# A change to a kernel

A Trainium2 kernel in raw Bass. Each change is traced through the code before it is run; then its result is given, and at the end why.

## The inputs

From the reference program:

~~~python
D_MODEL = 1024
BATCH = 1
SEQ = 512
DEPTH = 2
DEC_BATCH = 8
DEC_SEQ = 8
PAST_LEN = 256
PAGE_SIZE = 128
D_MIX = D_MODEL
D_A = D_MIX // 2
H_A = 8
DH_A = D_A // H_A
CHUNK = 128
D_B = D_MIX - D_A
H_B = 4
DV = D_B // H_B
DK = DV // 2
D_QK = H_B * 2 * DK
D_IN = 2 * D_A + 2 * D_QK + D_B
Q_BLOCK = 128
ATTN_SCALE = DK ** -0.5
NEG_INF = -1e30
N_GROUPS = 4
E_PER = 4
N_EXP = N_GROUPS * E_PER
TOP_K = 2
D_E = 256
EPS = 1e-6
kernel_name = "hymba_chunkmlp_diffattn_hmoe_step"
_drawn_inputs = setup_inputs
def setup_inputs(seed: int = 0) -> dict:
    key = jax.random.key(seed)
    ks = jax.random.split(key, 26)
    n_pages = PAST_LEN // PAGE_SIZE
    n_used = DEC_BATCH * n_pages
    n_pool = n_used + n_used // 4
    f = jnp.float32
    nrm = lambda k, shape, s: jax.random.normal(k, shape, f) * s
    gain = lambda k, shape: 1.0 + 0.02 * jax.random.normal(k, shape, f)
    page_table = jax.random.permutation(ks[4], n_pool)[:n_used].reshape(DEC_BATCH, n_pages).astype(jnp.int32)
    return {
        "x_prompt": nrm(ks[0], (BATCH, SEQ, D_MODEL), 1.0),
        "x_sample": nrm(ks[1], (DEC_BATCH, DEC_SEQ, D_MODEL), 1.0),
        "cache_k": nrm(ks[2], (DEPTH, n_pool, PAGE_SIZE, H_B, 2 * DK), 1.0),
        "cache_v": nrm(ks[3], (DEPTH, n_pool, PAGE_SIZE, H_B, DV), 1.0),
        "page_table": page_table,
        "norm1_g": gain(ks[5], (DEPTH, D_MODEL)),
        "w_in": nrm(ks[6], (DEPTH, D_MODEL, D_IN), D_MODEL ** -0.5),
        "a_vnorm_g": gain(ks[7], (DEPTH, D_A)),
        "a_ws": nrm(ks[8], (DEPTH, H_A, CHUNK, CHUNK), CHUNK ** -0.5),
        "a_bs": 1.0 + nrm(ks[9], (DEPTH, H_A, CHUNK), 0.02),
        "qn_g": gain(ks[10], (DEPTH, DK)),
        "kn_g": gain(ks[11], (DEPTH, DK)),
        "lam_q1": nrm(ks[12], (DEPTH, DK), 0.1),
        "lam_k1": nrm(ks[13], (DEPTH, DK), 0.1),
        "lam_q2": nrm(ks[14], (DEPTH, DK), 0.1),
        "lam_k2": nrm(ks[15], (DEPTH, DK), 0.1),
        "b_onorm_g": gain(ks[16], (DEPTH, DV)),
        "w_out": nrm(ks[17], (DEPTH, D_MIX, D_MODEL), D_MIX ** -0.5),
        "norm2_g": gain(ks[18], (DEPTH, D_MODEL)),
        "router_g": nrm(ks[19], (DEPTH, D_MODEL, N_GROUPS), D_MODEL ** -0.5),
        "router_e": nrm(ks[20], (DEPTH, D_MODEL, N_EXP), D_MODEL ** -0.5),
        "w_gate": nrm(ks[21], (DEPTH, N_EXP, D_MODEL, D_E), D_MODEL ** -0.5),
        "w_up": nrm(ks[22], (DEPTH, N_EXP, D_MODEL, D_E), D_MODEL ** -0.5),
        "w_down": nrm(ks[23], (DEPTH, N_EXP, D_E, D_MODEL), D_E ** -0.5),
    }
def setup_inputs(seed=0):
    import zlib
    import numpy as np
    out = dict(_drawn_inputs(seed))
    spreads = {}
    factors = {'a_vnorm_g': 8.108, 'a_bs': 9.624, 'b_onorm_g': 2.966, 'norm2_g': 4.162}
    for name, (base, spread) in spreads.items():
        noise = np.random.default_rng([zlib.crc32(name.encode()), seed]).standard_normal(out[name].shape)
        drawn = base * np.exp(spread * noise) if base else spread * noise
        out[name] = __import__('jax').numpy.asarray(drawn.astype(out[name].dtype))
    for name, factor in factors.items():
        out[name] = (out[name] * factor).astype(out[name].dtype)
    return out
~~~

## The kernel

This version passes the check below. Parts that the changes do not touch are left out, as marked.

~~~python
import math
from contextlib import ExitStack, contextmanager
import numpy as np
import concourse.bass as bass
from concourse import mybir
ALU = mybir.AluOpType
ACT = mybir.ActivationFunctionType
AX = mybir.AxisListType
F32 = mybir.dt.float32
BF16 = mybir.dt.bfloat16
P = 128
L = 2
D = 1024
KD = D // P
# ... lines 15 to 17 left out
SEQ = (0, 1, 2, TP, TP - 1)
# ... lines 19 to 22 left out
DK, DV = 64, 128
# ... lines 24 to 26 left out
E, G, EG = 16, 4, 4
DE = 256
NR = G + E
EPS = 1e-6
SCALE = DK ** -0.5
W = 512
HALF = KD // 2
PIECE = HALF * W
# ... lines 35 to 40 left out
W_LAYER = N_DENSE + E * PER_EXPERT
EXTRA = 2 * (TP * P + NROW) // P - 1
EXTRA += EXTRA % 2
# ... lines 44 to 50 stand in the diff
for _n, _w in _PAR:
    PAR[_n] = slice(_at, _at + _w)
    _at += _w
# ... lines 54 to 60 left out
C_CLASS = slice(C_SLOTS.stop, C_SLOTS.stop + E * E)
C_TIE, C_BASE, C_CAP = (slice(C_CLASS.stop + i * E, C_CLASS.stop + (i + 1) * E) for i in range(3))
C_MAP0, C_MAP1 = slice(4 * P + 16, 4 * P + 17), slice(4 * P + 17, 4 * P + 18)
# ... lines 64 to 73 stand in the diff
B_ONES, B_BEFORE, B_FOLD = (slice((4 + PAIRS + i) * P, (5 + PAIRS + i) * P) for i in range(3))
NC16 = (7 + PAIRS) * P
class Count:
# ... lines 77 to 79 left out
    def __init__(self, sem, name, totals, start=0, answers=None):
        self.sem, self.name, self.totals = sem, name, totals
# ... lines 82 to 88 left out
    def inc(self, *label, by=1):
        self.local += by
        self.where[(Count.layer, *label)] = (self.local, tuple(n for n, _, _ in Count.loops))
        return self.sem, by
# ... lines 93 to 99 left out
    def at(self, *label, less=0):
        local, names = (self.answers or self).where.get((Count.layer, *label), (1 + less, ()))
        return self.sem, self.value(local - less + (self.begin if self.answers else 0), names)
# ... lines 103 to 109 left out
def only_if(eng, cond, body, arrivals=(), uncounted=(), otherwise=None):
    before = {c: c.local for c in Count.every}
    with eng.If(cond):
        body()
    after = {c: c.local for c in Count.every}
    with eng.Else():
# ... lines 116 to 121 left out
        for c in before:
            if after[c] != c.local and c not in uncounted:
                if c in arrivals:
                    eng.wait_ge(c.sem, c.now())
                eng.sem_inc(c.sem, after[c] - c.local)
# ... lines 127 to 143 left out
    before = {c: c.local for c in Count.every}
# ... lines 145 to 152 left out
def program(nc, totals, d):
    Count.loops, Count.every, Count.layer = [], [], 0
    with ExitStack() as ctx:
        def sb(name, shape, dt=F32):
            return ctx.enter_context(nc.sbuf_tensor(name, shape, dt))
        def count(name, start=0, answers=None):
            return Count(ctx.enter_context(nc.semaphore(name)), name, totals, start, answers)
        h_rows = nc.dram_tensor("h_rows", [TOK, D], F32).ap()
        y_rows = nc.dram_tensor("y_rows", [2 * TOK, D], F32).ap()
        x = sb("x", [P, NT, D])
        ring = sb("ring", [P, RING, PIECE])
        hT_cols = sb("hT", [P, KD * TOK])
        hT = hT_cols[:, :].rearrange("p (k t) -> p k t", k=KD)
# ... lines 166 to 169 left out
        cat_cols = sb("cat", [P, KD * TOK])
        catT = cat_cols[:, :].rearrange("p (k t) -> p k t", k=KD)
        qz = cat_cols[:, 4 * TOK:8 * TOK].rearrange("p (t n) -> p t n", t=NT)
        hn = sb("hn", [P, 2, D])
        qS = hn[:, 0, :].rearrange("p (b h r) -> p b h r", b=NB, h=H)
        aTs = hn[:, 1, 0:3 * 2 * P].rearrange("p (b j h r) -> p b j h r", b=2, j=3, h=H)
        kva = sb("kva", [P, NT, W])
        v = sb("v", [P, NT, W])
        qk = sb("qk", [P, 2 * H * TOK])
        qT, kT = (qk[:, i * H * TOK:(i + 1) * H * TOK].rearrange("p (h t) -> p h t", h=H) for i in range(2))
# ... lines 180 to 185 stand in the diff
        sqj = sb("sqj", [P, 2, W])
        tmp = sb("tmp", [P, W])
        o_sb = sb("o_sb", [P, 2, W])
        oS = sb("oS", [P, W])
        fold = sb("fold", [P, 64])
        c32 = sb("c32", [P, NC32])
        c16 = sb("c16", [P, NC16], BF16)
        st = sb("st", [P, 640])
        lg = sb("lg", [P, NT, 20])
        cmpA = cat_cols[:, 0:NT * NR * EG].rearrange("p (n j) -> p n j", j=EG)
        cmpB = cat_cols[:, 512:512 + NT * NR * EG].rearrange("p (n j) -> p n j", j=EG)
# ... lines 197 to 201 left out
        hsT = hT_cols[:, 2 * D:4 * D].rearrange("p (b k t) -> p b k t", b=2, k=KD)
# ... lines 203 to 206 left out
        rows_of = sb("rows_of", [P, NT, E, 4], BF16)
# ... lines 208 to 216 left out
        isca = sb("isca", [P, E + EXTRA], mybir.dt.uint32)
        icur = sb("icur", [P, 2, 2], mybir.dt.uint32)
        flags = sb("flags", [P, 16], mybir.dt.int32)
        half = sb("half", [P, 64])
        pages = sb("pages", [1, NB * PAGES], mybir.dt.int32)
# ... lines 222 to 233 left out
        full = {u: count(f"full_{u}") for u in FIRST}
        read = {u: count(f"read_{u}", 1, full[u]) for u in FIRST}
        def bank(u, k=0):
            return ps[:, FIRST[u] + k, :]
        landed = [count(f"landed_{s}") for s in range(BUFFERS)]
# ... lines 239 to 245 stand in the diff
        k_stored, va_stored, v_stored, stored = count("k_stored"), count("va_stored"), count("v_stored"), count("stored")
        act_s, dve_s, pool_s = count("act_s"), count("dve_s"), count("pool_s")
        dve_c, pool_c = count("dve_c"), count("pool_c")
        pool_passed = ctx.enter_context(nc.semaphore("pool_passed"))
        x_ready = count("x_ready", NT)
        h_stored = count("h_stored")
        hs_in = [count(f"hs_in{b}") for b in range(2)]
        hs_used = [count(f"hs_used{b}", 1) for b in range(2)]
        y_out = [count(f"y_out{b}") for b in range(2)]
        hs_inx = [count(f"hs_inx{b}") for b in range(2)]
        y_outx = [count(f"y_outx{b}") for b in range(2)]
        early_in, low_in, high_in = ([count(f"{n}_in{t}") for t in range(NT)] for n in ("early", "low", "high"))
# ... lines 258 to 268 stand in the diff
        def halves(n):
            parts = SLOTS[n]
            return [(slice(0, P) if len(parts) == 1 else (LOW, HIGH)[i], pos, first) for i, (pos, first) in enumerate(parts)]
        USES = []
        for n in range(NSLOT + 1):
            if n < NSLOT:
                USES += [((pos, hf), (n, hf)) for hf in range(2) for pos, _ in SLOTS[n]]
            if n >= 1:
                USES += [((pos, 2), (n - 1, 2)) for pos, _ in SLOTS[n - 1]]
# ... lines 278 to 318 left out
        def _(sp):
            for c in [*read.values(), piece_used, kc_used, vc_used, x_ready, *hs_used]:
                sp.sem_inc(c.sem, c.begin)
            def x_load(t):
                n = NROW if t == TP else P
# ... lines 324 to 329 stand in the diff
                    if l * PER_LAYER + freed_before(i) + CREDIT > 0:
                        sp.wait_ge(piece_used.sem, l * PER_LAYER + (freed_before(i) + CREDIT))
                    if i == 2 and l == 0:
                        for t in range(1, NT):
                            x_load(t)
                        sp.dma_start(c32[:, P:NC32], d["c32"][:, P:NC32]).then_inc(*c32_in.inc(by=16))
                        sp.dma_start(cat_cols[:, 0:NC16], d["c16"]).then_inc(*c16_in.inc(by=16))
                    elif i == 2:
                        Count.layer = l - 1
                        sp.wait_ge(*high_in[TP].at("high"))
                        Count.layer = l
                    if i == N_DENSE:
                        sp.wait_ge(*full["O"].at("o", TP - 1))
                        sp.wait_ge(*full[SO_AT[3]].at("so", 3))
                    if i == N_DENSE + 2:
                        sp.wait_ge(*k_stored.at("k"))
                        sp.wait_ge(*v_stored.at("v"))
                    at = l * W_LAYER + i
                    if i >= N_DENSE:
                        pos, part = LOADS[i - N_DENSE]
                        if pos >= STILL:
                            if pos not in expert_at:
                                if not expert_at:
                                    sp.wait_ge(*dve_s.at("order"))
# ... lines 354 to 357 left out
                    sp.dma_start(piece(i), d["w"][bass.DynSlice(at, 1), :, :].rearrange("a p n -> (a p) n")
                                 ).then_inc(*landed[SLOT[i]].inc("w", i, by=16))
                n_extra = extra_slots(sp, "sp")
                def load(key, b, number, q):
                    e = sp.value_load(flags[0:1, bass.DynSlice(number + 1, 1)] if key == "x" else flags[0:1, number + 1:number + 2], min_val=0, max_val=E - 1)
                    for j in range(PER_EXPERT):
                        i = EXTRA_AT[key] + b * PER_EXPERT + j
                        sp.wait_ge(piece_used.sem, l * PER_LAYER + q * (2 * PER_EXPERT) + (max(i - RING + 1, W_LAYER) + CREDIT))
                        sp.dma_start(piece(i),
                                     d["w"][bass.DynSlice(l * W_LAYER + e * PER_EXPERT + (N_DENSE + j), 1), :, :].rearrange("a p n -> (a p) n")
                                     ).then_inc(*landed[SLOT[i]].inc("w", i, by=16))
                extras(sp, n_extra, load, arrivals=landed)
            for t in range(NT):
                n = NROW if t == TP else P
                sp.wait_ge(x_ready.sem, L * NT + t + 1)
                sp.dma_start(d["ys"] if t == TP else d["yp"][t * P:(t + 1) * P, :], x[0:n, t, :]).then_inc(*stored.inc(by=16))
            sp.wait_ge(stored.sem, stored.now())
            sp.wait_ge(*v_stored.at("v"))
            sp.wait_ge(*va_stored.at("va"))
            sp.wait_ge(*k_stored.at("k"))
        @block.gpsimd
        def _(pool):
            nc.gpsimd.memset(half[:, :], -0.5).then_inc(*pool_c.inc())
            pool.dma_start(pages[:, :], d["pages"]).then_inc(*pages_in.inc(by=16))
            def wait(sem, value):
                pool.wait_ge(sem, value)
                pool.sem_inc(pool_passed, 1)
            def rsqrt(dst, src, n, size, label, at=slice(0, P)):
                wait(pool_c.sem, pool_c.now())
                nc.gpsimd.tensor_scalar(stat["ms"][at, 0:n], src, 1.0 / size, EPS, ALU.mult, ALU.add).then_inc(*pool_c.inc())
                wait(pool_c.sem, pool_c.now())
                nc.gpsimd.tensor_tensor(dst, stat["ms"][at, 0:n], half[at, 0:n], ALU.pow).then_inc(*pool_c.inc(*label))
            def cache_load(b, l, buffer, table, arrived, used, view):
                wait(used.sem, l * NB + (b + 1))
                for g in range(PAGES):
                    page = pool.value_load(pages[0:1, b * PAGES + g:b * PAGES + g + 1], min_val=0, max_val=NPOOL - 1)
                    pool.dma_start(buffer(b % 2, g), view(d[table][bass.DynSlice(l * NPOOL + page, 1)])).then_inc(*arrived[b % 2].inc("kv", b, by=16))
# ... lines 395 to 398 left out
            for l in layers():
# ... lines 400 to 403 left out
                pool.dma_start(par[:, :], d["par"][bass.DynSlice(l, 1), :, :].rearrange("a p n -> (a p) n")).then_inc(*par_in.inc("par", by=16))
                for t in range(NT):
                    wait(*act_s.at("ss1", t))
                    rsqrt(stat["rs"][:, t:t + 1], stat["ss"][:, t:t + 1], 1, D, ("rs1", t))
                    if t == 2:
                        pool.dma_start(ws[:, :, :], d["ws"][bass.DynSlice(l, 1), :, :, :].rearrange("a p h t -> (a p) h t")).then_inc(*ws_in.inc("ws", by=16))
                if l == 0:
                    wait(*dve_s.at("blank"))
                    for t in range(NT):
                        pool.dma_start(y_rows[TOK + t * P:TOK + (t + 1) * P, :], blank).then_inc(*blank_out.inc(by=16))
                    wait(pages_in.sem, 16)
                    wait(blank_out.sem, blank_out.now())
                if l:
                    wait(piece_used.sem, l * PER_LAYER + CREDIT)
# ... lines 418 to 424 left out
                pool.dma_start(d["kp"][bass.DynSlice(l, 1), :, :, :].rearrange("a t p n -> (a p) t n"), kva[:, 0:TP, :]).then_inc(*k_stored.inc(by=16))
                pool.dma_start(d["ks"][bass.DynSlice(l, 1), :, :].rearrange("a p n -> (a p) n"), kva[LOW, TP, :]).then_inc(*k_stored.inc("k", by=16))
                wait(*read["S1"].at("z", "v", TP - 1))
                wait(*read["S0"].at("z", "kv"))
                pool.dma_start(d["vp"][bass.DynSlice(l, 1), :, :, :].rearrange("a t p n -> (a p) t n"), v[:, 0:TP, :]).then_inc(*v_stored.inc(by=16))
                pool.dma_start(d["vs"][bass.DynSlice(l, 1), :, :].rearrange("a p n -> (a p) n"), v[HIGH, TP, :]).then_inc(*v_stored.inc("v", by=16))
# ... lines 431 to 447 left out
                pool.dma_start(d["cvs"][bass.DynSlice(l, 1), :, :].rearrange("a p n -> (a p) n"), kva[HIGH, TP, :]).then_inc(*va_stored.inc("va", by=16))
# ... lines 449 to 463 left out
                def gather(b, index, key, landed):
# ... lines 465 to 468 left out
                    pool.indirect_dma_start(hs[:, b, :], None, h_rows, bass.IndirectOffsetOnAxis(index, 0),
                                            bounds_check=TOK - 1, oob_is_err=False).then_inc(*landed.inc("hs", *key, by=16))
                def scatter(b, index, key, landed):
                    wait(*read["O"].at("down", *key))
                    rows = y_rows[0:TOK, :] if key[0] == "m" and key[1] >= LAST else y_rows
                    pool.indirect_dma_start(rows, bass.IndirectOffsetOnAxis(index, 0), y_sb[:, b, :], None,
                                            bounds_check=rows.shape[0] - 1, oob_is_err=False).then_inc(*landed.inc("y", *key, by=16))
                wait(*h_stored.at("h", SEQ[-1]))
                def gather_main(m):
                    wait(*dve_s.at("rows", min(g for g, es in enumerate(GROUPS) if m in es)))
# ... lines 479 to 481 left out
                for n in range(NSLOT):
                    if n + 3 < NSLOT:
                        gather_main(n + 3)
                    if n == NSLOT - 2:
                        wait(*dve_s.at("flags"))
                        wait(*dve_s.at("idx", len(GROUPS) - 1))
# ... lines 488 to 493 left out
                def move(key, b, number, q):
                    def rows_at(table, more, c):
                        if key == "e":
                            return table[:, number + E + more:number + E + more + 1]
                        nc.gpsimd.tensor_copy(icur[:, b, c:c + 1], table[:, bass.DynSlice(number + (E + more), 1)]).then_inc(*pool_c.inc())
                        wait(pool_c.sem, pool_c.now())
# ... lines 500 to 511 left out
        def _(pe):
# ... lines 513 to 523 left out
            def claim(u):
                pe.wait_ge(read[u].sem, full[u].now(1))
            def keep_busy(n):
                claim("J")
                for _ in range(n):
                    pe.matmul(bank("J")[:, 0:P], ident, ident)
# ... lines 530 to 544 left out
            pe.wait_ge(id_in.sem, 16)
            keep_busy(12)
            for l in layers():
                if l:
                    pe.wait_ge(x_ready.sem, l * NT + 1)
# ... lines 550 to 552 left out
                def rows(name, c):
                    for t in range(TP):
# ... lines 555 to 557 left out
                        else:
# ... lines 559 to 561 left out
                            for hf in range(2):
                                pe.wait_ge(*read[f"T{hf}"].at("h1", t, hf))
# ... lines 564 to 571 left out
                def sample_rows(name, low, high):
                    claim("S0")
                    if name == "kv":
                        for hf in range(2):
                            pe.wait_ge(*read[f"T{hf}"].at("h1", TP, hf))
# ... lines 577 to 635 left out
                pe.wait_ge(*dve_s.at("ws"))
# ... lines 637 to 763 left out
                def logits(t, halves=(0, 1)):
                    for hf in halves:
                        if hf == 0:
                            claim("O")
                        pe.wait_ge(*read[f"T{hf}"].at("x", t, hf))
# ... lines 769 to 772 left out
                def token_ranks(places):
                    claim("I")
                    for n in places:
                        pe.wait_ge(*dve_s.at("M", SEQ[min(n, NT - 1)]))
# ... lines 777 to 819 left out
                def index_rows(g):
                    pe.wait_ge(*dve_s.at("onehot", g))
                    claim("I")
                    for n, s in enumerate(GROUPS[g]):
                        for t in range(NT):
                            ends = n == len(GROUPS[g]) - 1 and t == NT - 1
                            if s >= E:
                                mm(bank("I")[:, n * 4:n * 4 + 4], onehot[:, s % 4, t, :], rows_ofx[:, s - E, t, :],
                                   start=(t == 0), stop=(t == NT - 1), inc=full["I"].inc("idx", g) if ends else None)
                                continue
                            for at, pos, _ in halves(s):
                                mm(bank("I")[at, n * 4:n * 4 + 4], onehot[:, s % 4, t, at], rows_of[:, t, pos, :],
                                   start=(t == 0), stop=(t == NT - 1), inc=full["I"].inc("idx", g) if ends and at.stop == P else None)
# ... lines 833 to 842 left out
                def up(b, key, hf, parts):
# ... lines 844 to 846 left out
                    pe.wait_ge(*read[f"T{hf}"].at("tr", *key, hf))
# ... lines 848 to 860 left out
                def down(b, key, parts):
# ... lines 862 to 865 left out
                    for c in range(2):
                        for f in range(2):
                            for at, i in parts:
                                mm(bank("O", c)[at, :], actT[:, b, f, at], piece(i)[:, f * D + c * W:f * D + (c + 1) * W], start=(f == 0), stop=(f == 1),
# ... lines 870 to 876 left out
                    claim("T0")
                    while pending:
                        mm(bank("T0")[:, 0:P], ident, ident, tr=True)
# ... lines 880 to 886 stand in the diff
                    if n < NSLOT:
                        up(b, ("m", n), 0, weights(n, 0))
                        free(len(FREED[n, 0]))
                    if n >= 1:
                        turn_act(1 - b, ("m", n - 1))
                    if n < NSLOT:
                        up(b, ("m", n), 1, weights(n, 1))
                        free(len(FREED[n, 1]))
                    if n in INDEX_AT:
                        index_rows(INDEX_AT[n])
                    if n + 1 < NSLOT:
# ... lines 898 to 903 left out
                def slot(key, b, number, q):
                    i = EXTRA_AT[key] + b * PER_EXPERT
                    pe.reg_add(gathered[b], gathered[b], 16)
                    turn_in(b, (key, b), (hs_inx[b].sem, pe.snap(gathered[b])))
                    for hf in range(2):
# ... lines 909 to 916 left out
        def _(act):
            def store_rows(t, scaled=False):
                if not scaled:
                    act.wait_ge(*dve_s.at("hn2", t))
                act.dma_start(h_rows[t * P:(t + 1) * P, :], hn2[:, t, :]).then_inc(*h_stored.inc("h", t, by=16))
# ... lines 922 to 925 left out
            act.wait_ge(pool_c.sem, 1)
            for l in layers():
                nc.scalar.activation(scratch["ss1"][:, 0:1], half[:, 0:1], ACT.Square).then_inc(*act_s.inc("table"))
                def square(stage, t, first=False):
                    if not first:
                        act.wait_ge(act_s.sem, act_s.now())
                    nc.scalar.activation(scratch[stage], x[:, t, :], ACT.Square, accum_out=stat["ss"][:, t:t + 1]).then_inc(*act_s.inc(stage, t))
                def square_first(t):
                    act.wait_ge(x_in[t].sem, 16)
                    act.wait_ge(x_ready.sem, l * NT + (t + 1))
# ... lines 936 to 965 left out
                nc.scalar.activation(o_sb[HIGH, 0, 0:W], kva[HIGH, TP, :], ACT.Square, accum_out=stat["ssa"][HIGH, TP:TP + 1]).then_inc(*act_s.inc("ssa", TP))
# ... lines 967 to 989 left out
                act.wait_ge(*par_in.at("par"))
                for t in range(NT):
                    act.wait_ge(*full[f"T{t % 2}"].at("qT", t))
                    n = NROW if t == TP else P
                    nc.scalar.mul(qT[:, :, t * P:t * P + n], bank(f"T{t % 2}").rearrange("p (h t) -> p h t", h=H)[:, :, 0:n], par[:, PAR["qn"]]).then_inc(*read[f"T{t % 2}"].inc("qT", t))
# ... lines 995 to 1046 left out
                act.wait_ge(*pool_c.at("rs2", TP - 1))
# ... lines 1048 to 1063 left out
                for n in range(NSLOT + 1):
# ... lines 1065 to 1068 left out
                    if LAST < n < NSLOT:
                        for b in range(2):
                            act.wait_ge(*y_out[b].at("y", "m", last_slot(b, LAST)))
                        for t in range(2 * (n - LAST) - 2, min(2 * (n - LAST), NT)):
                            rows = NROW if t == TP else P
                            act.dma_start(y_low[0:rows, t, :], y_rows[TOK + t * P:TOK + t * P + rows, :]).then_inc(*early_in[t].inc("early", by=16))
# ... lines 1075 to 1077 left out
                def slot(key, b, number, q):
# ... lines 1079 to 1082 left out
                    act.wait_ge(y_outx[b].sem, act.snap(scattered[b]))
                    act.sem_inc(passed["act"], 1)
                def high_load(t):
                    n = NROW if t == TP else P
                    act.dma_start(y_high[0:n, t, :], y_rows[t * P:t * P + n, :]).then_inc(*high_in[t].inc("high", by=16))
# ... lines 1088 to 1091 left out
                def load_again():
                    scattered_mains()
                    for t in range(NT + 2):
                        if t < NT:
                            n = NROW if t == TP else P
                            act.wait_ge(*dve_s.at("low", t))
                            act.dma_start(y_low[0:n, t, :], y_rows[TOK + t * P:TOK + t * P + n, :]).then_inc(*low_in[t].inc("low", by=16))
# ... lines 1099 to 1106 left out
        def _(dve):
            vec = nc.vector
            def link(ins):
                ins.then_inc(*dve_c.inc())
                dve.wait_ge(dve_c.sem, dve_c.now())
# ... lines 1112 to 1114 left out
            def constants():
                dve.wait_ge(c32_in.sem, 16)
                dve.wait_ge(c16_in.sem, 16)
                vec.tensor_copy(c16[:, :], cat_cols[:, 0:NC16]).then_inc(*dve_s.inc("init"))
                rows = c32[:, C_ROWS].rearrange("p (t c) -> p t c", c=4)
                vec.tensor_copy(rows_of[:, :, :, :], rows.unsqueeze(2).to_broadcast([P, NT, E, 4]))
                vec.tensor_copy(rows_ofx[:, :, :, :], rows.unsqueeze(1).to_broadcast([P, EXTRA, NT, 4]))
            def norm_tile(stage, stage_r, gain):
                def scaled(t):
                    if stage == "h1":
                        dve.wait_ge(x_in[t].sem, 16)
                    dve.wait_ge(*pool_c.at(stage_r, t))
                    vec.tensor_scalar(hn2[:, t, :] if stage == "h2" else hn[:, t % 2, :], x[:, t, :], stat["rs"][:, t:t + 1], None, ALU.mult).then_inc(*dve_s.inc("hn" + stage[1], t))
# ... lines 1128 to 1134 stand in the diff
            def groups(ap, n, w):
                return ap.rearrange("p (n w) -> p n w", n=n)
            def wide(ap, n, w):
                return ap.unsqueeze(2).to_broadcast([P, n, w])
            def across(ap, n, w):
                return ap.unsqueeze(1).to_broadcast([P, n, w])
            for l in layers():
                def sums(name, t):
                    dve.wait_ge(*act_s.at("sq", name, t))
                    if name == "q":
# ... lines 1145 to 1152 stand in the diff
                        scaled(t)
# ... lines 1154 to 1159 stand in the diff
                for i in range(2):
                    link(vec.tensor_tensor(tmp[:, i * DK:(i + 1) * DK], lam[:, 2 * i * DK:(2 * i + 1) * DK], lam[:, (2 * i + 1) * DK:(2 * i + 2) * DK], ALU.mult))
                vec.tensor_reduce(stat["lam"][:, 0:2], groups(tmp[:, 0:2 * DK], 2, DK), AX.X, ALU.add).then_inc(*dve_s.inc("lamdot"))
# ... lines 1163 to 1165 left out
                for t in range(NT):
                    dve.wait_ge(*pool_c.at("rsk", t))
                    dve.wait_ge(*(read[f"S{t % 2}"].at("z", "k", t) if t < TP else read["S0"].at("z", "kv")))
                    at, n = (slice(0, P), P) if t < TP else (LOW, NROW)
                    z = groups(kva[at, t, :], 8, DK)
                    link(vec.tensor_tensor(z, z, stat["rsk"][at, 8 * t:8 * t + 8].unsqueeze(2).to_broadcast([n, 8, DK]), ALU.mult))
                    vec.tensor_tensor(z, z, par[at, PAR["kn"]].unsqueeze(1).to_broadcast([n, 8, DK]), ALU.mult).then_inc(*dve_s.inc("k", t))
                for t in range(NT):
                    sums("q", t)
                for t in range(NT):
                    dve.wait_ge(*pool_c.at("rsq", t))
                    dve.wait_ge(*(read[f"S{t % 2}"].at("z", "q", t) if t < TP else read["S0"].at("z", "qva")))
                    at, n = (slice(0, P), P) if t < TP else (LOW, NROW)
                    z = groups(qz[at, t, :], 8, DK)
                    vec.tensor_tensor(z, z, stat["rsk"][at, 8 * t:8 * t + 8].unsqueeze(2).to_broadcast([n, 8, DK]), ALU.mult).then_inc(*dve_s.inc("q", t))
# ... lines 1181 to 1193 left out
                def scale_va(t):
                    dve.wait_ge(*pool_c.at("rsa", t))
# ... lines 1196 to 1204 left out
                def mix(t):
# ... lines 1206 to 1214 left out
                    dve.wait_ge(dve_c.sem, dve_c.now())
# ... lines 1216 to 1237 left out
                def head_norm(t):
                    o = o_sb[:, t % 2, :] if t < TP else oS[:, :]
                    if t < TP:
                        dve.wait_ge(*full["O"].at("o", t))
                        dve.wait_ge(dve_c.sem, dve_c.now())
# ... lines 1243 to 1252 left out
                def head_scale(t):
                    o = groups(o_sb[:, t % 2, :] if t < TP else oS[:, :], H, DV)
                    dve.wait_ge(*pool_c.at("rso", t))
                    vec.tensor_tensor(o, o, wide(stat["rso"][:, 4 * t:4 * t + 4], H, DV), ALU.mult).then_inc(*dve_s.inc("o", t))
                def head_turned(t):
# ... lines 1258 to 1264 left out
                    vec.tensor_scalar(out, src, par[:, PAR["on"]], par[:, PAR["keep"]], ALU.mult, ALU.mult).then_inc(*read[u].inc("oT", t))
# ... lines 1266 to 1311 left out
                            sample_mix()
                        elif name == "ss":
                            sample_biggest(j)
# ... lines 1315 to 1321 stand in the diff
                lgg, lge = lg[:, :, 0:G], lg[:, :, G:20].rearrange("p t (g j) -> p t g j", g=G)
                first = c32[:, C_FIRST][:, 0:EG * EG].rearrange("p (j i) -> p j i", j=EG).unsqueeze(1).to_broadcast([P, 1 + G, EG, EG])
                def chosen(t):
                    dve.wait_ge(*full["O"].at("logits", t))
                    sets = 1 + G
                    both = tmp[:, 0:sets * EG * 2 * EG].rearrange("p (n j i) -> p n j i", j=EG, i=2 * EG)
                    A4, B4 = both[:, :, :, 0:EG], both[:, :, :, EG:2 * EG]
                    vec.tensor_copy(lg[:, t, :], bank("O")[:, t * NR:(t + 1) * NR]).then_inc(*read["O"].inc("logits", t))
                    dve.wait_ge(*read["O"].at("logits", t))
                    cols = lg[:, t, :].rearrange("p (s j) -> p s j", j=EG)
                    vi = cols.unsqueeze(2).to_broadcast([P, sets, EG, EG])
                    vj = cols.unsqueeze(3).to_broadcast([P, sets, EG, EG])
# ... lines 1334 to 1337 left out
                    link(vec.tensor_reduce(ranks, tmp[:, 0:sets * EG * 2 * EG].rearrange("p (n i) -> p n i", i=2 * EG), AX.X, ALU.add))
                    goh = stat["goh"][:, t * G:(t + 1) * G]
                    link(vec.tensor_scalar(goh, ranks[:, 0:G], 0.5, None, ALU.is_lt))
                    mine = slice(t * E, (t + 1) * E)
                    one, other = groups(selA[:, mine], G, EG), groups(win[:, mine], G, EG)
# ... lines 1343 to 1357 left out
                        ins = vec.scalar_tensor_tensor(R[:, at], bank("I")[:, at], 1.0, M[:, at], ALU.add, ALU.mult)
# ... lines 1359 to 1390 left out
                def early_hot(m):
                    hot(m, slice(0, TP - 1))
                    hot(m, slice(TP, NT))
# ... lines 1394 to 1404 left out
                def by_size():
                    size, at = stat["size"], stat["at"]
                    names = c32[:, C_SLOTS][:, 8:8 + E]
                    link(vec.scalar_tensor_tensor(size, stat["cnt"], float(E), c32[:, C_TIE], ALU.mult, ALU.add))
                    pairs = cat_cols[:, 0:E * E].rearrange("p (a b) -> p a b", a=E)
                    link(vec.tensor_tensor(pairs, across(size, E, E), wide(size, E, E), ALU.is_gt))
                    link(vec.tensor_tensor(pairs, pairs, groups(c32[:, C_CLASS], E, E), ALU.mult))
                    link(vec.tensor_reduce(at, pairs, AX.X, ALU.add))
                    link(vec.tensor_tensor(at, at, c32[:, C_BASE], ALU.add))
                    link(vec.tensor_tensor(order_of, across(at, E, E), wide(names, E, E), ALU.is_equal))
                    link(vec.tensor_tensor(pairs, order_of, across(names, E, E), ALU.mult))
                    link(vec.tensor_reduce(size, pairs, AX.X, ALU.add))
                    vec.tensor_copy(order[:, :], size).then_inc(*dve_s.inc("order"))
                def places_by_size():
                    link(vec.scalar_tensor_tensor(work, selB, 1024.0, R, ALU.mult, ALU.add))
                    n = E - STILL
                    marked = work.rearrange("p (t e) -> p t e", t=NT)
                    link(vec.tensor_tensor(moved, marked.unsqueeze(2).to_broadcast([P, NT, n, E]), order_of[:, STILL:E, :].unsqueeze(1).to_broadcast([P, NT, n, E]), ALU.mult))
                    both = groups(o_sb[:, 1, NT * E:NT * (E + n)], NT, n)
                    link(vec.tensor_reduce(both, moved, AX.X, ALU.add))
                    low = rows_of[:, :, STILL:E, 3]
                    link(vec.tensor_scalar(low, both, 1000.0, None, ALU.is_gt))
                    link(vec.scalar_tensor_tensor(placed_by[:, :, STILL:E], low, -1024.0, both, ALU.mult, ALU.add))
                def index(g):
                    dve.wait_ge(*full["I"].at("idx", g))
                    n = len(GROUPS[g])
                    cols = bank("I")[:, 0:4 * n].rearrange("p (s c) -> p s c", c=4)
                    s0 = GROUPS[g][0]
                    link(vec.tensor_reduce(work[:, 0:n], cols[:, :, 0:3], AX.X, ALU.add))
                    vec.tensor_scalar(igat[:, s0:s0 + n], work[:, 0:n], SKIP, None, ALU.add).then_inc(*dve_s.inc("rows", g))
                    vec.scalar_tensor_tensor(work[:, 4:4 + n], cols[:, :, 3], float(TOK), work[:, 0:n], ALU.mult, ALU.add).then_inc(*read["I"].inc("idx", g))
                    dve.wait_ge(*read["I"].at("idx", g))
                    vec.tensor_scalar(isca[:, s0:s0 + n], work[:, 4:4 + n], SKIP, None, ALU.add).then_inc(*dve_s.inc("idx", g))
                    dve.wait_ge(*dve_s.at("idx", g))
                def main_group(g):
                    for s in GROUPS[g]:
# ... lines 1441 to 1447 stand in the diff
                        link(vec.scalar_tensor_tensor(work, work, P + 0.5, work, ALU.is_lt, ALU.mult))
                        link(vec.tensor_reduce(stat["vt"], work.rearrange("p (t e) -> p t e", t=NT), AX.X, ALU.add))
                        link(vec.scalar_tensor_tensor(work, work, 0.5, selB, ALU.is_gt, ALU.mult))
                        link(vec.tensor_reduce(stat["rank"][:, 0:NT], work.rearrange("p (t e) -> p t e", t=NT), AX.X, ALU.add))
                        link(vec.tensor_copy(rows_ofx[:, s - E, :, 3], stat["rank"][:, 0:NT]))
                        link(vec.tensor_scalar(win, win, float(P), None, ALU.subtract))
                        ins = one_hot(s, slice(0, P), stat["vt"])
                        if s != GROUPS[g][-1]:
                            link(ins)
                        else:
                            ins.then_inc(*dve_s.inc("onehot", g))
                def logits_down():
                    link(vec.tensor_tensor(lg[:, :, :], lg[:, :, :], wide(stat["rs"], NT, NR), ALU.mult))
                    link(vec.tensor_copy(stat["ex"].rearrange("p (t n) -> p t n", t=NT), lg[:, :, G:NR]))
                    link(vec.tensor_reduce(stat["gm"], lgg, AX.X, ALU.max))
                    link(vec.tensor_tensor(lgg, lgg, wide(stat["gm"], NT, G), ALU.subtract))
                    link(vec.tensor_reduce(stat["em"], ex, AX.X, ALU.max))
                    link(vec.tensor_tensor(ex, ex, wide(stat["em"], NT * G, EG), ALU.subtract))
                    vec.tensor_copy(lg[:, :, G:20], stat["ex"].rearrange("p (t n) -> p t n", t=NT)).then_inc(*dve_s.inc("lgsub"))
                def gate_values():
# ... lines 1468 to 1471 left out
                    link(vec.tensor_copy(stat["ex"].rearrange("p (t n) -> p t n", t=NT), lg[:, :, G:20]))
# ... lines 1473 to 1478 left out
                    link(vec.tensor_tensor(em, em, wide(stat["gw"], NT, G), ALU.mult))
                    g80 = gates[:, :, :].rearrange("p t e -> p (t e)")
                    link(vec.tensor_tensor(groups(g80, NT * G, EG), ex, wide(stat["em"], NT * G, EG), ALU.mult))
# ... lines 1482 to 1521 left out
                def in_turned(b, key):
                    for hf in range(2):
                        dve.wait_ge(*full[f"T{hf}"].at("tr", *key, hf))
                        g = par[:, PAR["g2"]][:, hf * HALF:(hf + 1) * HALF].unsqueeze(2).to_broadcast([P, HALF, P])
                        vec.tensor_tensor(hsT[:, b, hf * HALF:(hf + 1) * HALF, :], bank(f"T{hf}").rearrange("p (j t) -> p j t", j=HALF),
                                          g, ALU.mult).then_inc(*read[f"T{hf}"].inc("tr", *key, hf))
# ... lines 1528 to 1532 left out
                    add_rows(t, stat["gAB"][:, NT + t:NT + t + 1], y_low, early_in[t].at("early")).then_inc(*dve_s.inc("low", t))
                    dve.wait_ge(*dve_s.at("low", t))
# ... lines 1535 to 1558 stand in the diff
                    for t in range(2 * (n - LAST) - 4, 2 * (n - LAST) - 2) if n >= LAST + 2 else []:
                        add_low(t)
                add_low(TP)
# ... lines 1562 to 1565 left out
                def add_late():
                    for t in range(NT):
                        link(add_rows(t, stat["late"][:, t:t + 1], y_low, low_in[t].at("low")))
# ... lines 1569 to 1575 stand in the diff
                    if l + 1 < L:
# ... lines 1577 to 1584 stand in the diff
                            turned(t - 4)
                        if t == NT + 3:
                            sums("k", 1)
                        Count.layer = l
        return totals
_SHAPES = [("yp", (4 * P, D)), ("ys", (NROW, D)), ("kp", (L, TP, P, W)), ("vp", (L, TP, P, W)), ("ks", (L, NROW, W)),
           ("vs", (L, NROW, W)), ("cvs", (L, NROW, W))]
def layout(a):
    f = np.float32
    def blocks(w):
        k, n = w.shape
        return w.reshape(k // (HALF * P), HALF, P, n // W, W).transpose(3, 0, 2, 1, 4).reshape(-1, P, PIECE)
    w_in, w_out = a["w_in"], a["w_out"]
    w = np.empty((L * W_LAYER, P, PIECE), f)
    for l in range(L):
# ... lines 1600 to 1604 left out
        for e in range(E):
            at = N_DENSE + PER_EXPERT * e
            parts[at:at + 2] = blocks(np.concatenate([a["w_gate"][l, e], a["w_up"][l, e]], axis=1))
            parts[at + 2] = a["w_down"][l, e].reshape(2, P, D).transpose(1, 0, 2).reshape(P, 2 * D)
# ... lines 1609 to 1615 stand in the diff
    for l in range(L):
        init = 0.8 - 0.6 * math.exp(-0.3 * l)
        par[l, :, PAR["init"]] = init
        par[l, :, PAR["keep"]] = 1.0 - init
    put("kn", a["kn_g"][:, None, :])
    put("av", a["a_vnorm_g"][:, None, :])
    put("lam", np.concatenate([a["lam_q1"], a["lam_k1"], a["lam_q2"], a["lam_k2"]], axis=1)[:, None, :])
    bs = a["a_bs"].reshape(L, 4, 2, P).transpose(0, 2, 1, 3).reshape(L, 2, 4 * P)
    put("bs", np.repeat(bs, DHA, axis=1))
    router = np.concatenate([a["router_g"], a["router_e"]], axis=2)
    put("router", router.reshape(L, KD, P, 20).transpose(0, 2, 1, 3).reshape(L, P, KD * 20))
# ... lines 1627 to 1632 left out
    j, i = np.divmod(np.arange(EG * EG), EG)
    c32[:, C_FIRST.start:C_FIRST.start + EG * EG] = i < j
    a16 = np.arange(E)
    c32[:, C_TRI] = (a16[None, :] < a16[:, None]).reshape(1, -1)
# ... lines 1637 to 1648 left out
    c32[:, C_ROWS] = rows.reshape(P, -1)
# ... lines 1650 to 1664 left out
        at = B_SAMPLE.start + g * P
        c16[0:32, at:at + 64] = -1e30
        c16[0:32, at + 64:at + P] = np.where(ok, 0.0, -1e30)
    same = np.arange(64)
# ... lines 1669 to 1675 stand in the diff
    }
def build(nc, arrays, totals):
    d = {n: nc.dram_tensor(f"in_{n}", v.shape, mybir.dt.from_np(v.dtype), kind="ExternalInput").ap() for n, v in arrays.items()}
# ... lines 1679 to 1681 left out
def kernel(**inputs):
# ... lines 1683 to 1691 left out
    return (o["yp"].reshape(1, 4 * P, D), o["ys"].reshape(NB, NS, D), o["kp"].reshape(L, 1, 4 * P, H, 2 * DK),
            o["vp"].reshape(L, 1, 4 * P, H, DV), o["ks"].reshape(L, NB, NS, H, 2 * DK), o["vs"].reshape(L, NB, NS, H, DV),
            o["cvs"].reshape(L, NB, NS, HA * DHA))
~~~

## The check

Each version is built for the chip and then run in the instruction-level simulator with its race detector on. The run must end, and the outputs must be finite and agree with the reference within bounds. A version can fail by a data race, a semaphore race, a deadlock, NaN or inf, wrong values, a read of memory that it has not written, or a refusal by the build. The simulator fills memory that was never written with NaN and refuses most reads of bytes that still belong to an earlier tile.

## Change 1, to the kernel above

~~~diff
--- before.py
+++ after.py
@@ -44,7 +44,7 @@
 PER_LAYER = W_LAYER + EXTRA * PER_EXPERT
 SKIP = 65536.0
 CREDIT = 8
-_PAR = [("g1", KD), ("g2", KD), ("qn", 1), ("on", 1), ("keep", 1), ("init", 1), ("kn", DK), ("av", W),
+_PAR = [("g2", KD), ("qn", 1), ("on", 1), ("keep", 1), ("init", 1), ("kn", DK), ("av", W),
         ("lam", 4 * DK), ("bs", 4 * P), ("router", KD * 20)]
 PAR = {}
 _at = 0
@@ -64,10 +64,10 @@
 B_ID, B_CAUSAL = slice(0, P), slice(P, 2 * P)
 B_SWAP, B_SWAP_CAUSAL = slice(2 * P, 3 * P), slice(3 * P, 4 * P)
 PAIRS = NB // 2
-STILL = 2
-CLASSES = [[0], [1], [e for e in range(STILL, E) if e % EG != EG - 1], [e for e in range(E) if e % EG == EG - 1]]
-FIRST_PLACE = [0, 1, STILL, E - G]
-SLOTS = [[(0, 0)], [(1, 0)], [(2, 0)], [(2, P), (11, 0)], [(3, 0)], [(4, 0)], [(9, 0), (10, 0)], [(5, 0)], [(6, 0)], [(7, 0)], [(8, 0)],
+STILL = 3
+CLASSES = [[0], [1], [2], [e for e in range(STILL, E) if e % EG != EG - 1], [e for e in range(E) if e % EG == EG - 1]]
+FIRST_PLACE = [0, 1, 2, STILL, E - G]
+SLOTS = [[(0, 0)], [(1, 0)], [(2, 0)], [(3, 0)], [(3, P), (11, 0)], [(4, 0)], [(9, 0), (10, 0)], [(5, 0)], [(6, 0)], [(7, 0)], [(8, 0)],
          [(12, 0)], [(12, P), (15, 0)], [(13, 0)], [(14, 0)]]
 NSLOT = len(SLOTS)
 B_SAMPLE = slice(4 * P, 4 * P + PAIRS * P)
@@ -180,6 +180,7 @@
         hn2 = qk[:, :].rearrange("p (t n) -> p t n", t=NT)
         par = sb("par", [P, NPAR])
         ws = sb("ws", [P, HA, P])
+        g1_sb = sb("g1_sb", [P, L, KD])
         kc = sb("kc", [P, 2, H, PAGES * P])
         vc = sb("vc", [P, 2, PAGES, W])
         blank = vc[:, 0, :, :].rearrange("p g n -> p (g n)")
@@ -239,7 +240,7 @@
         piece_used = count("piece_used", CREDIT)
         x_in = [count(f"x_in{t}") for t in range(NT)]
         c32_in, c16_in = count("c32_in"), count("c16_in")
-        par_in, ws_in = count("par_in"), count("ws_in")
+        par_in, ws_in, g1_in = count("par_in"), count("ws_in"), count("g1_in")
         kc_in, vc_in = ([count(f"{n}_in{b}") for b in range(2)] for n in ("kc", "vc"))
         kc_used, vc_used = count("kc_used", 2), count("vc_used", 2)
         pages_in = count("pages_in")
@@ -258,11 +259,11 @@
         id_in, blank_out = count("id_in"), count("blank_out")
         passed = {e: ctx.enter_context(nc.semaphore(f"passed_{e}")) for e in ("sp", "act", "dve", "pe")}
         block = ctx.enter_context(nc.Block())
-        GROUPS = [range(0, 1), range(1, 2), range(2, 4), range(4, 8), range(8, 12), range(12, NSLOT)]
+        GROUPS = [range(0, 1), range(1, 2), range(2, 3), range(3, 7), range(7, 11), range(11, NSLOT)]
         GROUPS += [range(E + 4 * i, E + 4 * i + 4) for i in range(EXTRA // 4)]
         EXTRA_AT = {"e": W_LAYER, "x": W_LAYER + 2 * PER_EXPERT}
-        INDEX_AT = {0: 2, 1: 3, 2: 4, 4: 5, 6: 6, 8: 7}
-        PLACES_AT = {5: 6, 7: 7}
+        INDEX_AT = {1: 3, 3: 4, 5: 5, 7: 6, 9: 7}
+        PLACES_AT = {1: 3, 3: 4, 5: 5, 6: 6, 8: 7}
         LAST = [n for n, parts in enumerate(SLOTS) if parts[0][0] >= E - G][0]
         def last_slot(b, below=NSLOT):
             return max(n for n in range(below) if n % 2 == b)
@@ -324,6 +325,7 @@
                 sp.dma_start(x[0:n, t, :], d["xs"] if t == TP else d["xp"][t * P:(t + 1) * P, :]).then_inc(*x_in[t].inc(by=16))
             x_load(0)
             sp.dma_start(c32[:, C_ID], d["c32"][:, C_ID]).then_inc(*id_in.inc(by=16))
+            sp.dma_start(g1_sb[:, :, :], d["g1"]).then_inc(*g1_in.inc(by=16))
             for l in layers():
                 expert_at = {}
                 for i in [*(AHEAD if l else range(RING)), *range(RING, W_LAYER)]:
@@ -880,7 +882,9 @@
                 index_rows(0)
                 keep_busy(4)
                 index_rows(1)
-                keep_busy(16)
+                keep_busy(4)
+                index_rows(2)
+                keep_busy(12)
                 turn_in(0, ("m", 0), hs_in[0].at("hs", "m", 0))
                 for n in range(NSLOT + 1):
                     b = n % 2
@@ -1128,7 +1132,7 @@
                 def turned(t, halves=(0, 1)):
                     for hf in halves:
                         dve.wait_ge(*full[f"T{hf}"].at("x" if stage == "h2" else stage, t, hf))
-                        g = par[:, PAR[gain]][:, hf * HALF:(hf + 1) * HALF].unsqueeze(2).to_broadcast([P, HALF, P])
+                        g = gain[:, hf * HALF:(hf + 1) * HALF].unsqueeze(2).to_broadcast([P, HALF, P])
                         vec.tensor_tensor(hT[:, hf * HALF:(hf + 1) * HALF, t * P:(t + 1) * P],
                                           bank(f"T{hf}").rearrange("p (j t) -> p j t", j=HALF), g, ALU.mult).then_inc(*read[f"T{hf}"].inc("x" if stage == "h2" else stage, t, hf))
                 return scaled, turned
@@ -1145,8 +1149,8 @@
                         dve.wait_ge(dve_c.sem, dve_c.now())
                     vec.tensor_reduce(stat["ssk"][:, 8 * t:8 * t + 8], groups(sqj[:, t % 2, :], 8, DK), AX.X, ALU.add).then_inc(*dve_s.inc("ss" + name, t))
                 if l == 0:
-                    dve.wait_ge(*par_in.at("par"))
-                    scaled, turned = norm_tile("h1", "rs1", "g1")
+                    dve.wait_ge(g1_in.sem, 16)
+                    scaled, turned = norm_tile("h1", "rs1", g1_sb[:, 0, :])
                     for t in range(NT):
                         if t == NT - 1:
                             sums("k", 0)
@@ -1154,6 +1158,7 @@
                         turned(t)
                     sums("k", 1)
                     constants()
+                dve.wait_ge(*par_in.at("par"))
                 dve.wait_ge(*ws_in.at("ws"))
                 vec.tensor_tensor(ws[:, :, :], ws[:, :, :], across(c32[:, C_CAUSAL], HA, P), ALU.mult).then_inc(*dve_s.inc("ws"))
                 lam = par[:, PAR["lam"]]
@@ -1315,7 +1320,7 @@
                 for t in (TP - 1, TP):
                     head_norm(t)
                     head_scale(t)
-                scaled, turned = norm_tile("h2", "rs2", "g2")
+                scaled, turned = norm_tile("h2", "rs2", par[:, PAR["g2"]])
                 flat = placed[:, :, :]
                 selA, selB, R, win, work = (flat[:, i, :] for i in range(5))
                 ex = stat["ex"].rearrange("p (n j) -> p n j", j=EG)
@@ -1441,7 +1446,6 @@
                         for at, pos, first in halves(s):
                             ins = one_hot(s, at, placed_by[:, :, pos], first)
                     ins.then_inc(*dve_s.inc("onehot", g))
-                    index(g)
                 def extra_group(g):
                     for s in GROUPS[g]:
                         link(vec.scalar_tensor_tensor(work, win, 0.5, win, ALU.is_gt, ALU.mult))
@@ -1535,24 +1539,29 @@
                 def gated(b, key):
                     dve.wait_ge(*act_s.at("sil", *key))
                     vec.tensor_tensor(act_sb[:, b, :], sil[:, b, :], bank(f"S{b}")[:, DE:2 * DE], ALU.mult).then_inc(*read[f"S{b}"].inc("gu", *key))
-                for g in range(2):
+                for g in range(STILL):
+                    if g == STILL - 1:
+                        early_hot(g)
                     hot(g, slice(TP - 1, TP), g)
                     index(g)
-                by_size()
+                logits_down()
                 in_turned(0, ("m", 0))
-                places_by_size()
-                logits_down()
                 for n in range(NSLOT):
-                    if n in INDEX_AT:
-                        g = INDEX_AT[n]
-                        (main_group if g < 6 else index)(g)
+                    if n == 0:
+                        by_size()
+                    if n == 1:
+                        places_by_size()
                     if n in PLACES_AT:
-                        extra_group(PLACES_AT[n])
+                        g = PLACES_AT[n]
+                        (main_group if g < 6 else extra_group)(g)
                     if n == 3:
                         gate_values()
                     if n == 4:
                         extra_plan()
+                    if n == 5:
                         late_gates()
+                    if n in INDEX_AT:
+                        index(INDEX_AT[n])
                     if n + 1 < NSLOT:
                         in_turned((n + 1) % 2, ("m", n + 1))
                     gated(n % 2, ("m", n))
@@ -1569,7 +1578,7 @@
                 extras(dve, n_extra, slot, done=add_late)
                 def add_high(t):
                     add_rows(t, stat["gAB"][:, t:t + 1], y_high, high_in[t].at("high")).then_inc(*x_ready.inc())
-                scaled, turned = norm_tile("h1", "rs1", "g1")
+                scaled, turned = norm_tile("h1", "rs1", g1_sb[:, min(l + 1, L - 1), :])
                 for t in range(NT + 4):
                     if 2 <= t < NT + 2:
                         add_high(t - 2)
@@ -1577,8 +1586,6 @@
                         Count.layer = l + 1
                         if 3 <= t < NT + 3:
                             scaled(t - 3)
-                        if t == 4:
-                            dve.wait_ge(*par_in.at("par"))
                         if t == NT + 3:
                             sums("k", 0)
                         if t >= 4:
@@ -1609,7 +1616,6 @@
     par = np.zeros((L, P, NPAR), f)
     def put(name, value):
         par[:, :, PAR[name]] = value
-    put("g1", a["norm1_g"].reshape(L, KD, P).transpose(0, 2, 1))
     put("g2", a["norm2_g"].reshape(L, KD, P).transpose(0, 2, 1))
     put("qn", np.concatenate([a["qn_g"], a["qn_g"]], axis=1)[:, :, None])
     put("on", a["b_onorm_g"][:, :, None])
@@ -1669,7 +1675,7 @@
     c16[:, B_FOLD.start:B_FOLD.start + 64] = (r[:, None] // (2 * NS) == same[None, :] // NS) & (r[:, None] % NS == same[None, :] % NS)
     return {
         "xp": a["x_prompt"].reshape(4 * P, D), "xs": a["x_sample"].reshape(NROW, D),
-        "w": w, "par": par, "ws": a["a_ws"].transpose(0, 3, 1, 2),
+        "w": w, "par": par, "g1": a["norm1_g"].reshape(L, KD, P).transpose(2, 0, 1), "ws": a["a_ws"].transpose(0, 3, 1, 2),
         "ck": a["cache_k"].transpose(0, 1, 4, 3, 2).reshape(L * NPOOL, P, H, P),
         "cv": a["cache_v"].reshape(L * NPOOL, P, W),
         "pages": a["page_table"].reshape(1, -1).astype(np.int32), "c32": c32, "c16": c16,
~~~

### Trace

1. Hunks in order.
- `_PAR` loses `("g1", KD)`, so later `PAR` slices shift down 8 columns.
- `STILL` goes 2 to 3, and `CLASSES`, `FIRST_PLACE` and `SLOTS` are redrawn.
- New SBUF tile `g1_sb` [P, 2, 8] fp32, 64 bytes a partition; new semaphore `g1_in`.
- `GROUPS`, `INDEX_AT` and `PLACES_AT` change.
- SP gains a DMA of `d["g1"]`.
- PE gains `index_rows(2)` before `turn_in(0, ("m", 0), ...)`: bank I, one-hot slot 2.
- `norm_tile` takes an AP as gain; the DVE `par_in` wait moves.
- `index(g)` leaves `main_group`; the DVE order of `by_size`, `places_by_size`, `logits_down`, `late_gates`, `index` changes.
- The `t == 4` wait on `par_in` goes; the host layout drops `put("g1")` and adds `"g1"`.

2. `g1` data. The host array is `reshape(L, KD, P).transpose(2, 0, 1)`, so element [p, l, k] is `norm1_g[l, k*128+p]`. The old one was `transpose(0, 2, 1)`, [l, p, k] of the same element. The DMA puts [128, 2, 8] into `g1_sb[:, :, :]`: shapes agree. The gain becomes `g1_sb[:, 0, :]`, [P, 8]; `gain[:, 0:4].unsqueeze(2).to_broadcast([P, 4, P])` is the same operand form as the `par` slice, one SBUF input beside a PSUM input starting at the same partition. It is legal for VectorE.

3. Who waits for `g1_sb`? SP increments `g1_in` by 16; DVE has `dve.wait_ge(g1_in.sem, 16)` before the first `turned`. The Trainium skill's DMA page says that only the full 16 means all data landed, and 16 is what is waited for. Layer 1 reads `g1_sb[:, min(l + 1, L - 1), :]` = index 1, on the same engine after that wait; the tile is loaded once and never rewritten. The reload hazard that `par` had does not arise here.

4. Do the lost `par_in` waits leave a reader bare? In layer 0 the wait now stands after `constants()`. Before it DVE runs `scaled` (reads `stat["rs"]`), `turned` (now `g1_sb`) and `sums` (`sqj`); none reads `par`. The next reads, `lam` and `PAR["kn"]`, come after. In layer 1 the tail `turned(t - 4)` uses `g1_sb`, and the wait at the head of the layer is unconditional with `Count.layer` 1. ACT keeps its own `act.wait_ge(*par_in.at("par"))` before `par[:, PAR["qn"]]`. PE's router reads come after DVE's h2 work, which is behind the wait. Pool's waits before reloading `par` are left out; no new `par` reader appears. Closed.

5. Slots. `SLOTS` new: positions 0, 1, 2, 3, (3,P)+11, 4, 9+10, 5, 6, 7, 8, then 12, 12P+15, 13, 14. That is 11 + 4 = 15, as before. Classes: {0}, {1}, {2}, then 4, 5, 6, 8, 9, 10, 12, 13, 14 (nine, positions 3 to 11), then 3, 7, 11, 15 (positions 12 to 15). `FIRST_PLACE` 0, 1, 2, 3, 12 fits. `LAST` stays 11. Groups 0, 1, 2, 3-6, 7-10, 11-14 cover all slots once. The lines building `C_CAP`, `LOADS` and `FREED` are left out.

6. Is every group indexed on both sides? PE: 0, 1, 2 before the loop, then 3, 4, 5, 6, 7 at n = 1, 3, 5, 7, 9. DVE: `for g in range(STILL)` does 0, 1, 2; `PLACES_AT` builds 3, 4, 5, 6, 7 at n = 1, 3, 5, 6, 8; `INDEX_AT` reads at 1, 3, 5, 7, 9. Each one-hot precedes its index, and since `main_group` no longer calls `index(g)` there is no double read.

7. One-hot slots, `s % 4`. Group 2 writes slot 2; group 3 (s = 3..6) writes 3, 0, 1, 2. Its first write on DVE at n = 1 follows `index(2)`, which waited `full["I"].at("idx", 2)`, so PE has read slots 0 to 2. Group 4 (n = 3) follows `index(3)` at n = 1; group 5 (n = 5) follows `index(4)` at n = 3; group 6 (n = 6) follows `index(5)`; group 7 (n = 8) follows `index(6)` at n = 7. Layer 1's `early_hot(2)` follows layer 0's `index(7)`. No overwrite precedes its reader.

8. Can DVE and PE lock? At n = 1 DVE stops in `index(3)`. PE at n = 1 needs `in_turned(1)` and `gated(0)`, both issued by DVE in trip 0, then reaches `index_rows(3)`, which needs `onehot 3`, just produced. A middle trip, n = 5: `in_turned(5)` and `gated(4)` come from trip 4. The last, n = 9: `extra_group(7)` at 8. Before the loop, PE's order `index_rows(0)`, `(1)`, `(2)`, `turn_in(0)` matches DVE's; `claim("I")` is answered by `read["I"].inc("idx", g)`.

9. Pool: at n = 0 `gather_main(3)` waits `dve_s.at("rows", 3)`, issued in DVE trip 1. That trip needs slots 1 gathered and slot 0 gated, not scatter 0, which is queued behind the gather. PE turns slot 3 in at the end of trip 2. Group 4's first gather (slot 7) is at pool n = 4, rows from trip 3; group 5's (slot 11) at n = 8, from trip 5. No circle.

10. SP: `sp.wait_ge(*dve_s.at("order"))` is met at the first load of position 3 or above. `by_size` now sits at n = 0, after `in_turned(0)`. That depends on gather 0 and PE's transpose, neither needing an expert piece. Positions 0 and 1 load without `order`, so PE can run slots 0 and 1. Released.

11. Position 2's one-hot: `early_hot(2)` fills tiles 0 to 2 and TP, then `hot(2, slice(TP - 1, TP), 2)` the other and increments `onehot 2`. All tiles are ranked by then. `rows_of[:, :, STILL:E, 3]` is now positions 3 up; who fills column 3 of position 2 is in left-out lines. `places_by_size` runs at n = 1 just before `main_group(3)`, its first reader; `order_of` comes from n = 0. PE's reads of `rows_of` for groups 0 to 2 are over by then.

12. Scratch `work`. `index` writes `work[:, 0:8]`; `places_by_size` rewrites all of `work` from `selB` and `R`, so earlier remains do not matter. At n = 5 the order is `main_group(5)`, `late_gates`, `index(5)`: `index` does not fall between `extra_plan` (n = 4) and `late_gates`. `extra_group(6)` begins by rewriting `work` from `win`. `main_group(5)` now follows `extra_plan`, so `placed_by` must survive it; the body of `extra_plan` and the place of `placed_by` are left out. Likewise whether `moved` or `pairs` shares bytes with a buffer alive from trip 0. `pairs` is `cat_cols[:, 0:256]`; printed lines show no live use of `cat` there, its matmul operands having been consumed before the logits.

13. `logits_down` moves ahead of `in_turned(0)`; it reads `lg` and `stat["rs"]`, both ready, and increments `lgsub` earlier for ACT. `gate_values` still comes at n = 3, `late` values are used only from n = 13, and flags are waited on by Pool at n = 13.

14. Weighing. No printed line gives a fault. The riskiest new access is layer 1's read of `g1_sb` with its wait removed, closed by `dve.wait_ge(g1_in.sem, 16)` in layer 0. The remaining doubt is the unseen scratch of `extra_plan` and `moved`, which would give wrong values or a race. The forecast is a pass.

Verdict before the run: it passes the check (chance of passing: 78 in 100).

### Result

The version failed with a data race.

~~~text
RaceCondition: Single-core race (core 0)
READ(st) without proper synchronization with prior op WRITE(st) which is Pool instruction #111, but this READ is only synchronized with Pool instructions through #109.
Prior Instruction I-2393 :  PL TensorTensor out=[dt.float32@st_set+8:[[640, 128], [1, 1]]] in=[dt.float32@st_set+459:[[640, 128], [1, 1]], dt.float32@half_set:[[64, 128], [1, 1]]] op=AluOpType.pow  update:S[pool_c]++1
Current Instruction I-10258 : DVE TensorTensor wait:S[dve_s]>=108 out=[dt.float32@lg_set:[[100, 128], [1, 100]]] in=[dt.float32@lg_set:[[100, 128], [1, 100]], dt.float32@st_set+5:[[640, 128], [1, 5], [0, 20]]] op=AluOpType.mult  update:S[dve_c]++1
~~~

## Trying a fix

DVE reads five columns from `st_set+5`, multiplying the 100 columns of `lg`: the first line of `logits_down`, with `stat["rs"]`. The prior writer, Pool #111, is the `pow` of `rsqrt` at `st_set+8`, column 3, tile TP - 1, last in `SEQ`. DVE is ordered only through Pool #109. ACT has the wait on `pool_c.at("rs2", TP - 1)`; likely DVE scales no such tile itself, so it has none. Before the change `in_turned(0)` came first: the gather behind it waits `h_stored` for `SEQ[-1]`, likely stored after ACT's wait, and its transpose reaches DVE. The change put `logits_down()` ahead, so step 13's "both ready" lacks a wait. A repair must order DVE behind that increment. A wait inside `logits_down` keeps the new order; moving the call back would undo it.

~~~diff
--- before.py
+++ after.py
@@ -1462,4 +1462,5 @@
                             ins.then_inc(*dve_s.inc("onehot", g))
                 def logits_down():
+                    dve.wait_ge(*pool_c.at("rs2", TP - 1))
                     link(vec.tensor_tensor(lg[:, :, :], lg[:, :, :], wide(stat["rs"], NT, NR), ALU.mult))
                     link(vec.tensor_copy(stat["ex"].rearrange("p (t n) -> p t n", t=NT), lg[:, :, G:NR]))
~~~

The wait names the increment of the reported write, and Pool's earlier writes of the other four columns come before it. Pool's norm work for this tile stands ahead of its gathers and does not need `lgsub`, so no circle arises. No count or space changes. A second race from the reordered DVE work, in `extra_plan` or other left-out scratch, may have been hidden; that is the main risk. Chance of passing: 80 in 100.

The patched version passed the check.

The patched version passed, so the added wait closes the reported race. It was not run on a chip. The patch cures the fault and keeps `logits_down()` ahead of `in_turned(0, ("m", 0))`, giving up only a start of the logit scaling before `rs2` of TP - 1. That the other four columns come earlier in Pool's order rests on left-out calls, as does ACT's scaling of the last tile. No other printed place needs mending.

## Why change 1 failed

The rule is that a read must be ordered behind the write of every column of its operand, here by a wait on the writer's increment or by a chain of waits through other engines. Until the change, the wait for PE's turned bank in `in_turned(0, ("m", 0))` gave DVE that order.

`index(2)` does not replace it: it orders DVE after PE's `index_rows(2)`, whose printed waits are `dve_s.at("onehot", g)` and `claim("I")`, neither of them behind Pool's `rs2` of TP - 1.

On a chip nothing else orders the pair: the Trainium skill's page "Trainium Architecture — The Big Picture" calls unsynced concurrent access to the same memory a real hazard. DVE could scale tile TP-1's logits by a stale factor; how often is not run.

The trace in hindsight. Step 13 went wrong: "it reads `lg` and `stat["rs"]`, both ready". `lg` is ready, since DVE waits for its own write of it (`dve.wait_ge(*read["O"].at("logits", t))`); for `rs` no wait was quoted. Readiness was assumed from the place in the program, although the writer is Pool. The printed code gave the hint: `act.wait_ge(*pool_c.at("rs2", TP - 1))` and `store_rows(t, scaled=False)`, whose wait on `hn2` is skipped when `scaled` is true. That asks which DVE wait covers column 3, and the printed part of the chain ran through `in_turned(0, ("m", 0))`, which the diff puts after the read.

Step 13 also says the `late` values are used from n = 13; `stat["late"]` is read in `add_late`, after the loop. What n = 13 reads is `gAB`. Step 14's "No printed line gives a fault" is false for the moved call of `logits_down()`, and it ranked the wrong access, `g1_sb`, as riskiest. The doubts it kept about `extra_plan` and `moved` were not faults the check found: the patched version has the same lines there.

To carry over. When a block moves ahead of a call that waits on another engine, list each operand written by a different engine and find the wait, or the chain of waits, that still covers every column of it, including a tile whose scaling a different engine took over.
